# A change to a kernel

A Trainium2 kernel in Tile. Each change is traced through the code before it is run; then its result is given, and at the end why.

## The inputs

From the reference program:

~~~python
D_MODEL = 2048
BATCH = 1
SEQ = 256
DEPTH = 2
N_MIXERS = 2
N_ATTN_LAYERS = (DEPTH + N_MIXERS - 1) // N_MIXERS
N_RNN_LAYERS = DEPTH // N_MIXERS
GRID_W = 64
ROPE_THETA = 10000.0
HEAD_DIM = 128
N_Q_HEADS = D_MODEL // HEAD_DIM
N_KV_HEADS = 4
GQA_GROUP = N_Q_HEADS // N_KV_HEADS
Q_BLOCK = 128
ROPE_AXIS_DIM = HEAD_DIM // 2
ROPE_FREQS = ROPE_AXIS_DIM // 2
QKV_DIM = (N_Q_HEADS + 2 * N_KV_HEADS) * HEAD_DIM
D_RNN = D_MODEL
RNN_BLOCK_W = 256
RNN_BLOCKS = D_RNN // RNN_BLOCK_W
CONV_W = 4
CONV_LEFT = 2
CONV_RIGHT = CONV_W - 1 - CONV_LEFT
LRU_C = 8.0
D_FF = -(-8 * D_MODEL // (3 * 256)) * 256
EPS = 1e-6
kernel_name = "hybrid_axial_gqa_rglru_encoder"
_drawn_inputs = setup_inputs
def setup_inputs(seed: int = 0) -> dict:
    key = jax.random.key(seed)
    ks = jax.random.split(key, 24)
    f32 = jnp.float32
    def nrm(k, shape, fan_in):
        return jax.random.normal(k, shape, f32) * (fan_in ** -0.5)
    def small(k, shape, scale=0.01):
        return jax.random.normal(k, shape, f32) * scale
    u = jax.random.uniform(ks[15], (N_RNN_LAYERS, 2, D_RNN), f32, minval=0.9, maxval=0.999)
    s_lam = u ** (1.0 / LRU_C)
    rnn_lambda = jnp.log(s_lam) - jnp.log1p(-s_lam)
    return {
        "x": jax.random.normal(ks[0], (BATCH, SEQ, D_MODEL), f32),
        "norm_mix": 1.0 + small(ks[1], (DEPTH, D_MODEL), 0.02),
        "norm_ffn": 1.0 + small(ks[2], (DEPTH, D_MODEL), 0.02),
        "attn_w_qkv": nrm(ks[3], (N_ATTN_LAYERS, D_MODEL, QKV_DIM), D_MODEL),
        "attn_q_gain": 1.0 + small(ks[4], (N_ATTN_LAYERS, HEAD_DIM), 0.02),
        "attn_k_gain": 1.0 + small(ks[5], (N_ATTN_LAYERS, HEAD_DIM), 0.02),
        "attn_w_o": nrm(ks[6], (N_ATTN_LAYERS, N_Q_HEADS * HEAD_DIM, D_MODEL), N_Q_HEADS * HEAD_DIM),
        "rnn_w_in": nrm(ks[7], (N_RNN_LAYERS, D_MODEL, 2 * D_RNN), D_MODEL),
        "rnn_conv_w": nrm(ks[8], (N_RNN_LAYERS, CONV_W, D_RNN), CONV_W),
        "rnn_conv_b": small(ks[9], (N_RNN_LAYERS, D_RNN)),
        "rnn_w_a": nrm(ks[10], (N_RNN_LAYERS, 2, RNN_BLOCKS, RNN_BLOCK_W, RNN_BLOCK_W), RNN_BLOCK_W),
        "rnn_b_a": small(ks[11], (N_RNN_LAYERS, 2, D_RNN)),
        "rnn_w_i": nrm(ks[12], (N_RNN_LAYERS, 2, RNN_BLOCKS, RNN_BLOCK_W, RNN_BLOCK_W), RNN_BLOCK_W),
        "rnn_b_i": small(ks[13], (N_RNN_LAYERS, 2, D_RNN)),
        "rnn_lambda": rnn_lambda,
        "rnn_w_out": nrm(ks[14], (N_RNN_LAYERS, D_RNN, D_MODEL), D_RNN),
        "ffn_w_gate": nrm(ks[16], (DEPTH, D_MODEL, D_FF), D_MODEL),
        "ffn_w_up": nrm(ks[17], (DEPTH, D_MODEL, D_FF), D_MODEL),
        "ffn_w_down": nrm(ks[18], (DEPTH, D_FF, D_MODEL), D_FF),
    }
def setup_inputs(seed=0):
    import zlib
    import numpy as np
    out = dict(_drawn_inputs(seed))
    spreads = {}
    factors = {'norm_mix': 3.765,
     'norm_ffn': 2.669,
     'attn_q_gain': 8.0,
     'attn_k_gain': 8.0,
     'rnn_b_a': 44.938,
     'rnn_b_i': 32.626,
     'rnn_conv_b': 3.228}
    for name, (base, spread) in spreads.items():
        noise = np.random.default_rng([zlib.crc32(name.encode()), seed]).standard_normal(out[name].shape)
        drawn = base * np.exp(spread * noise) if base else spread * noise
        out[name] = __import__('jax').numpy.asarray(drawn.astype(out[name].dtype))
    for name, factor in factors.items():
        out[name] = (out[name] * factor).astype(out[name].dtype)
    return out
~~~

## The kernel

This version passes the check below. Lines that stand in the diff are not repeated here, as marked.

~~~python
from contextlib import ExitStack
from functools import partial
import numpy as np
import concourse.bacc as bacc
import concourse.bass as bass
import concourse.tile as tile
from concourse import mybir
from concourse._compat import with_exitstack
from concourse.bass_utils import run_bass_kernel_spmd
F32 = mybir.dt.float32
F32R = mybir.dt.float32r
AF = mybir.ActivationFunctionType
ALU = mybir.AluOpType
AX = mybir.AxisListType
P = 128
S = 256
D = 2048
KT = D // P
NQ = 16
NKV = 4
GROUP = NQ // NKV
NBLK = 8
# ... lines 23 to 36 stand in the diff
LATE = ((10, 23, 15, 13), (5, 15, 17, 9))
GATE_BUFS = 4
WHEN = (18, 25, 32, 39, 42, 46, 50, 54, 58, 60, 62, 64, 66, 70, 74)
WHEN_LAST = (5, 9, 13, 17, 19, 20, 21, 24, 24, 25, 26, 27, 33, 39, 39)
PK = {}
_o = 0
for _n, _w in (
    ("norm_mix", 32), ("gains", 2), ("norm_ffn", 32), ("conv_w", 64), ("conv_b", 16),
    ("b_a", 32), ("b_i", 32), ("lam", 32),
):
    PK[_n] = _o
    _o += _w
PKW = _o
PK0 = 34
AXES = [64 * a + 32 * h + f for h in range(2) for a in range(2) for f in range(32)]
@with_exitstack
def trunk(ctx, tc, w, out):
    nc = tc.nc
    act, dve, pool, pe, sync = nc.scalar, nc.vector, nc.gpsimd, nc.tensor, nc.sync
    cst = ctx.enter_context(tc.tile_pool(name="cst", bufs=1))
    wp = ctx.enter_context(tc.tile_pool(name="wp", bufs=3))
    xp = ctx.enter_context(tc.tile_pool(name="xp", bufs=16))
    tp = ctx.enter_context(tc.tile_pool(name="tp", bufs=2))
    scope = [tp]
    ps_a = ctx.enter_context(tc.tile_pool(name="ps_a", bufs=4, space=bass.MemoryType.PSUM))
    ps_m = ctx.enter_context(tc.tile_pool(name="ps_m", bufs=4, space=bass.MemoryType.PSUM))
    uid = [0]
    def nm(s):
        uid[0] += 1
        return f"{s}_{uid[0]}"
    def tmp(tag, shape=(P, S), dt=F32, bufs=2):
        pl = tp if tag in COMMON else scope[-1]
        return pl.tile(list(shape), dt, tag=tag, name=nm(tag), bufs=bufs)
    newest = {}
    def follow(i, j):
        tc.add_manual_dep(
            i.ins, j.ins.name,
# ... lines 74 to 127 stand in the diff
        waiting.append((clock[0] + delay, fn))
    def step():
        clock[0] += 1
        due = [i for i, (t, _) in enumerate(waiting) if t <= clock[0]]
        if due:
            waiting.pop(due[0])[1]()
    def flush():
        while waiting:
# ... lines 136 to 149 stand in the diff
                else:
                    pe.matmul(acc, w, xs[k], start=(k == 0), stop=stop)
                if n % 2:
                    step()
# ... lines 154 to 190 stand in the diff
        dve.tensor_tensor(t, acc[:, :S], t, ALU.add)
        return t
# ... lines 193 to 213 stand in the diff
    class Norm:
# ... lines 215 to 251 stand in the diff
        t = tmp("rsq_t" if shape[1] == S else "rsq_s", shape)
        table_act(t, v, AF.Ln)
        table_act(r, t, AF.Exp, scale=-0.5)
        dve.tensor_tensor(t, v, r, ALU.mult)
# ... lines 256 to 266 stand in the diff
            follow(i, prev[0])
        prev[0] = i
    def table_act(*a, **k):
        table_op(act.activation(*a, **k))
    def ln_exp_tables():
        table_op(act.preload_act_table_set("natural_log_exp_and_others"))
    ln_exp_tables()
    n0 = Norm("norm_mix", 0)
# ... lines 275 to 295 stand in the diff
            act.activation(t, src, AF.Copy, scale=gq)
        for src in (rope_c, rope_s):
# ... lines 298 to 305 stand in the diff
            dve.tensor_scalar(dg[:, a * P : (a + 1) * P], ident, ebt[:, a : a + 1], None, ALU.mult)
        dve.tensor_scalar(ms, ms, 1.0 / D, EPS, ALU.mult, ALU.add)
        r_t.append(rsqrt(ms, "rt0"))
        keys_values()
        pst = ps_m.tile([P, 2 * S], F32, tag="pm", name=nm("pm"))
        for a in range(2):
            sl = slice(a * P, a * P + P)
            pe.matmul(pst[:, sl], ones, dg[:, sl], start=True, stop=True)
# ... lines 314 to 320 stand in the diff
    def rope_sum(y, tabs, dst, eng=pool):
        c, s = tabs
        b = tmp("hb")
        for i in range(2):
            j = 1 - i
            eng.tensor_tensor(b[64 * j : 64 * j + 64], y[64 * i : 64 * i + 64], s[64 * i : 64 * i + 64], ALU.mult)
        eng.tensor_tensor(dst, y, c, ALU.mult)
        eng.tensor_tensor(dst, dst, b, ALU.add)
    def key(h, acc):
        y = evac(acc, "hy")
        sq = tmp("hsq" if h < 2 else "hq")
        act.activation(sq, y, AF.Square)
        pair = tmp("pr", (P, 2, S)) if h % 2 == 0 else None
        kf.extend([pair[:, i, :] for i in range(2)] if pair is not None else [])
        rope_sum(y, rope[1], kf[h], dve if h < 2 else pool)
        def stage():
            pst = ps_m.tile([P, 2 * S], F32, tag="pm", name=nm("pm"))
            pe.matmul(pst[:, :S], ones, sq, start=True, stop=True)
            v = tmp("fg")
            dve.scalar_tensor_tensor(v, pst[:, :S], 1.0 / P, eb, ALU.mult, ALU.add)
            dve.tensor_tensor(kf[h], kf[h], rsqrt(v, "fu"), ALU.mult)
            split(kT[h], kf[h])
        later(KEYS[h], stage)
# ... lines 344 to 352 stand in the diff
        t = evac(acc, "hy")
        def stage():
            pst = ps_m.tile([P, 2 * S], F32, tag="pm", name=nm("pm"))
            for a in range(2):
                pe.transpose(pst[:, a * P : (a + 1) * P], t[:, a * P : (a + 1) * P], ident)
            for a in range(2):
                src, r = pst[:, a * P : (a + 1) * P], r_t[0][:, a : a + 1]
                act.activation(vt[h][:, 0, a, :], src, AF.Copy, scale=r)
                dve.scalar_tensor_tensor(vt[h][:, 1, a, :], src, r, vt[h][:, 0, a, :].bitcast(F32), ALU.mult, ALU.subtract)
        later(VALUE, stage)
    for h in range(NKV):
        value(h, project(n0.xs))
    sync.dma_start(out=pk[:, PK0:], in_=w["pk"][:, PK0:])
    def attend(h, acc, dst):
        late = h >= NQ - 1
        eng = dve if late else pool
        d_sum, d_sc, d_turn, d_val = LATE[h - NQ] if h >= NQ - 2 else USUAL
        g = h // GROUP
        y = evac(acc, "hy")
        q = tmp("hq")
        rope_sum(y, rope[0], q, eng)
        qs = tmp("qs", (P, 2 * S), F32R)
        split(qs, q)
        ms = tmp("ms", (P, 2))
        def sums():
            yt = ps_m.tile([P, 2, P], F32, tag="pm", name=nm("pm"))
            for a in range(2):
                pe.transpose(yt[:, a, :], y[:, a * P : (a + 1) * P], ident)
            for a in range(2):
                act.activation(yt[:, a, :], yt[:, a, :], AF.Square, accum_out=ms[:, a : a + 1])
        def scores():
            sc = ps_m.tile([P, 2, S], F32, tag="pm", name=nm("pm"))
            for a in range(2):
                three(sc[:, a, :], qs[:, a * P : (a + 1) * P], qs[:, S + a * P : S + (a + 1) * P], kT[g], True, True)
            v = tmp("hv2", (P, 2))
            dve.scalar_tensor_tensor(v, ms, 1.0 / P, ebt, ALU.mult, ALU.add)
            f = rsqrt(v, "hf2")
            mx = tmp("mx", (P, 2))
            dve.tensor_reduce(mx, sc, AX.X, ALU.max, negate=True)
            dve.tensor_tensor(mx, mx, f, ALU.mult)
            pr = tmp("pr", (P, 2, S))
            sm = tmp("sm", (P, 2))
            for a in range(2):
                o = slice(a, a + 1)
                table_act(pr[:, a, :], sc[:, a, :], AF.Exp, bias=mx[:, o], scale=f[:, o], accum_out=sm[:, o])
            rs = tmp("rs", (P, 2))
            dve.reciprocal(rs, sm)
            for a in range(2):
                eng.tensor_scalar(pr[:, a, :], pr[:, a, :], rs[:, a : a + 1], 1.0, ALU.mult, ALU.mult)
            def turn():
                pt = ps_m.tile([P, 2, S], F32, tag="pm", name=nm("pm"))
                for b in range(2):
                    for a in range(2):
                        pe.transpose(pt[:, b, a * P : (a + 1) * P], pr[:, a, b * P : (b + 1) * P], ident)
                pT = [tmp(f"pT{b}", (P, 2 * S), F32R) for b in range(2)]
                for b in range(2):
                    act.copy(pT[b][:, :S], pt[:, b, :])
                    dve.tensor_tensor(pT[b][:, S:], pt[:, b, :], pT[b][:, :S].bitcast(F32), ALU.subtract)
                def values():
                    po = ps_m.tile([P, 2 * S], F32, tag="pm", name=nm("pm"))
                    for b in range(2):
                        three(po[:, :S], vt[g][:, 0, b, :], vt[g][:, 1, b, :], pT[b], b == 0, b == 1)
                    split(dst, po[:, :S])
                later(d_val, values)
# ... lines 417 to 425 stand in the diff
    ncs = cst.tile([P, 32], F32, tag="ncs", name="ncs")
    def decay_constants():
        lam = pk[:, PK["lam"] : PK["lam"] + 32]
        e, s, s2, q = (tmp(f"lr{i}", (P, 32), bufs=1) for i in range(4))
        dve.tensor_scalar(s, lam, -1.0, None, ALU.mult)
        dve.tensor_tensor(e, lam, s, ALU.max)
        table_act(e, e, AF.Exp, scale=-1.0)
        dve.tensor_scalar(s2, e, 2.0, None, ALU.add)
        dve.reciprocal(s2, s2)
        dve.tensor_tensor(e, e, s2, ALU.mult)
        dve.tensor_tensor(s2, e, e, ALU.mult)
        dve.tensor_scalar(q, s2, 2.0 / 15.0, 2.0 / 13.0, ALU.mult, ALU.add)
        for d in (11, 9, 7, 5, 3, 1):
            dve.tensor_tensor(q, q, s2, ALU.mult)
            dve.tensor_scalar(q, q, 2.0 / d, None, ALU.add)
        dve.tensor_tensor(q, q, e, ALU.mult)
        dve.scalar_tensor_tensor(q, s, 0.0, q, ALU.max, ALU.add)
        dve.tensor_scalar(cs, q, LRU_C, None, ALU.mult)
        dve.tensor_scalar(ncs, q, -LRU_C, None, ALU.mult)
    def end_attention():
        decay_constants()
        at.close()
# ... lines 448 to 495 stand in the diff
            o = xc if k == 3 else run
            dve.scalar_tensor_tensor(o, b[:, k : k + S], col("conv_w", KT * k + ct), run, ALU.mult, ALU.add)
        xs = tmp("xs", (P, 2 * S), F32R, bufs=4)
# ... lines 499 to 508 stand in the diff
        if n >= 4 * NBLK:
            return
        b, g = divmod(n, 4)
        lo = tmp("glo", (P, 4, P), F32R, bufs=GATE_BUFS)
        hi = tmp("ghi", (P, 4, P), F32R, bufs=GATE_BUFS)
        raw = tmp("graw", (P, 4, P), bufs=2)
        sync.dma_start(out=raw, in_=w["w_gates"][b, :, 4 * g : 4 * g + 4, :])
        act.copy(hi, raw)
        pool.tensor_tensor(lo, raw, hi[:].bitcast(F32), ALU.subtract)
        gate_w[n] = hi, lo
    class Block:
        def __init__(self, b):
            self.b = b
            self.eng = pool if b < NBLK - 1 else dve
            self.xcs, self.ys = [], []
            self.gate, self.th, self.hs = {}, {}, {}
        def gelu(self):
            for y in self.ys:
                table_act(y, y, AF.Gelu_apprx_tanh)
        def gates(self, g):
            b = self.b
            hi, lo = gate_w.pop(4 * b + g)
            pst = ps_m.tile([P, 2 * S], F32, tag="pm", name=nm("pm"))
            for j in range(2):
                o = pst[:, j * S : (j + 1) * S]
                for k in range(2):
                    m = 2 * k + j
                    x = self.xcs[k][1]
                    three(o, hi[:, m, :], lo[:, m, :], x, k == 0, k == 1)
            load_gates(4 * b + g + GATE_BUFS)
            for j in range(2):
                bias = col("b_a" if g < 2 else "b_i", (g % 2) * KT + 2 * b + j)
                sg = tmp(f"sg{g}")
                table_act(sg, pst[:, j * S : (j + 1) * S], AF.Sigmoid, bias=bias)
                if g >= 2:
                    pool.tensor_tensor(sg, sg, self.xcs[j][0], ALU.mult)
                else:
                    self.th[g, j] = pst[:, j * S : (j + 1) * S]
                    c = g * KT + 2 * b + j
                    table_act(self.th[g, j], sg, AF.Tanh, scale=cs[:, c : c + 1])
                self.gate[g, j] = sg
        def decay(self, d, j):
            a, th, c = self.gate[d, j], self.th[d, j], d * KT + 2 * self.b + j
            table_act(a, a, AF.Exp, scale=ncs[:, c : c + 1])
            q = tmp("sq", bufs=4)
            act.activation(q, a, AF.Square)
            dve.scalar_tensor_tensor(th, q, 1.0, th, ALU.add, ALU.mult)
        def scan(self, d, j):
            a, th = self.gate[d, j], self.th[d, j]
            table_act(th, th, AF.Sqrt)
            dve.tensor_tensor(th, th, self.gate[2 + d, j], ALU.mult)
            h = tmp("h", bufs=4)
            if d == 0:
                dve.tensor_tensor_scan(h, a, th, 0.0, ALU.mult, ALU.add)
            else:
                dve.tensor_tensor_scan(h[:, ::-1], a[:, ::-1], th[:, ::-1], 0.0, ALU.mult, ALU.add)
                self.eng.tensor_tensor(self.hs[j], self.hs[j], h, ALU.add)
            self.hs.setdefault(j, h)
        def finish(self, j):
# ... lines 568 to 574 stand in the diff
        blk, nxt = nxt, Block(b + 1) if b + 1 < NBLK else None
        if blk:
            work = [partial(blk.gates, g) for g in range(4)]
            work += [partial(blk.decay, *u) for u in units]
            work += [partial(blk.scan, *u) for u in units]
            work += [blk.gelu] + [partial(blk.finish, j) for j in range(2)]
            when = WHEN if nxt else WHEN_LAST
# ... lines 582 to 588 stand in the diff
        if blk:
            blk.ys = [gelu_branch(2 * b + i) for i in range(2)]
    def end_recurrence():
        rt.close()
# ... lines 593 to 602 stand in the diff
    f = np.float32
    nf = P // 4
    freqs = f(10000.0) ** (-np.arange(nf, dtype=f) / f(nf))
    p = np.array(AXES)
    t = np.arange(S)
    axis, half, fr = p // 64, (p % 64) // 32, freqs[p % 32]
    pos = np.where(axis[:, None] == 0, (t // GRID_W)[None, :], (t % GRID_W)[None, :]).astype(f)
    ang = pos * fr[:, None]
    sgn = np.where(half == 0, f(1.0), f(-1.0))[:, None]
    eye = np.eye(P, dtype=f)
    return np.ascontiguousarray(np.concatenate([np.cos(ang), np.sin(ang) * sgn, eye], 1).astype(f))
def kernel(**inp):
    inp = {k: np.asarray(v) for k, v in inp.items()}
    pk = np.concatenate(
        [
            _feat(inp["norm_mix"]), np.stack([inp["attn_q_gain"][0], inp["attn_k_gain"][0]], 1)[AXES],
            _feat(inp["norm_ffn"]), _feat(inp["rnn_conv_w"][0]),
            _feat(inp["rnn_conv_b"][0]), _feat(inp["rnn_b_a"][0]), _feat(inp["rnn_b_i"][0]),
            _feat(inp["rnn_lambda"][0]),
        ],
        1,
    )
    w_qkv = inp["attn_w_qkv"][0]
    heads = np.arange((NQ + NKV) * P).reshape(-1, P)[:, AXES].reshape(-1)
    w_qk, w_v = w_qkv[:, heads], w_qkv[:, (NQ + NKV) * P :]
    w_k = w_qk[:, NQ * P :].reshape(4, 4, P, 2, 2, P).transpose(0, 3, 2, 4, 1, 5)
    w_k = np.ascontiguousarray(w_k).reshape(8, P, HALF, P)
    arr = {
        "x": np.ascontiguousarray(inp["x"][0].reshape(S, KT, P).transpose(2, 1, 0)),
        "xt": np.ascontiguousarray(inp["x"][0].reshape(2, P, D).transpose(1, 0, 2)),
        "pk": np.ascontiguousarray(pk),
# ... lines 634 to 659 stand in the diff
~~~

## The check

Each version is built for the chip and then run in the instruction-level simulator with its race detector on. The run must end, and the outputs must be finite and agree with the reference within bounds. A version can fail by a data race, a semaphore race, a deadlock, NaN or inf, wrong values, a read of memory that it has not written, or a refusal by the build. The simulator fills memory that was never written with NaN and refuses most reads of bytes that still belong to an earlier tile. Tile gives a tile its slot at its first write; tiles of one tag take their slots in the order in which the code first writes them, while other ready work may be reordered; a deadlock over slots is found when the kernel is built.

## Change 1, to the kernel above

~~~diff
--- before.py
+++ after.py
@@ -23,14 +23,18 @@
 DFF = 5632
 PARTS = [16, 14, 14]
 HALF = 8
-COMMON = {"ss", "sq", "nv", "nr", "rsq_t", "fg", "fu"}
+CHUNK = HALF * P
+WIDE = 512
+NW = D // WIDE
+COMMON = {"nsq", "ssq", "nm", "nr", "rsq_s"}
 EPS = 1e-6
 LRU_C = 8.0
 GRID_W = 64
-FRONT = 4
 WARM = 11
 FIRST = 17
 NORM = 9
+TURN = 8
+SPREAD = 22
 KEYS = (24, 26, 30, 36)
 VALUE = 21
 USUAL = (17, 22, 17, 7)
@@ -74,54 +78,60 @@
             mybir.DependencyInfo(mybir.DependencyClass.NoSync, mybir.DependencyReason.DATA),
             reason="order",
         )
-    def load_half(src, n, pieces=1, then=None):
-        raw = wp.tile([P, HALF, P], F32, tag="raw", name=nm("raw"), bufs=5)
-        hi = wp.tile([P, HALF, P], F32R, tag="hi", name=nm("hi"), bufs=5)
-        lo = wp.tile([P, HALF, P], F32R, tag="lo", name=nm("lo"), bufs=5)
-        newest["load"] = sync.dma_start(out=raw[:, :n, :], in_=src[:, :n, :])
+    def load_half(src, pieces=1, then=None):
+        raw = wp.tile([P, CHUNK], F32, tag="raw", name=nm("raw"), bufs=5)
+        hi = wp.tile([P, CHUNK], F32R, tag="hi", name=nm("hi"), bufs=5)
+        lo = wp.tile([P, CHUNK], F32R, tag="lo", name=nm("lo"), bufs=5)
+        newest["load"] = sync.dma_start(out=raw.rearrange("p (a b) -> p a b", a=src.shape[1]), in_=src)
         for i in range(pieces):
-            sl = slice(i * n // pieces, (i + 1) * n // pieces)
+            sl = slice(i * CHUNK // pieces, (i + 1) * CHUNK // pieces)
             if i == pieces - 1 and then:
                 then()
-            newest["cast"] = act.copy(hi[:, sl, :], raw[:, sl, :])
-            dve.tensor_tensor(lo[:, sl, :], raw[:, sl, :], hi[:, sl, :].bitcast(F32), ALU.subtract)
-        return [(hi[:, i, :], lo[:, i, :]) for i in range(n)]
-    def halves(src, kt):
-        return [(src[:, a : min(a + HALF, kt), :], min(HALF, kt - a)) for a in range(0, kt, HALF)]
+            newest["cast"] = act.copy(hi[:, sl], raw[:, sl])
+            dve.tensor_tensor(lo[:, sl], raw[:, sl], hi[:, sl].bitcast(F32), ALU.subtract)
+        return hi, lo
+    def halves(src):
+        return [src[:, a : a + HALF, :] for a in range(0, KT, HALF)]
+    def pairs(src):
+        return [src[c] for c in range(src.shape[0])]
     def out_order(src):
-        both = [halves(src[j], KT) for j in range(KT)]
-        return [both[j][i] for i in range(2) for j in range(FRONT)] + sum(both[FRONT:], [])
+        groups = [pairs(src[g]) for g in range(NW)]
+        return groups[0][:-1] + groups[1][:-1] + groups[0][-1:] + groups[1][-1:] + sum(groups[2:], [])
     def ffn_order(l):
-        at = np.cumsum([0] + PARTS)
-        units = [sum((halves(w[f"w_{m}{l}"][i], KT) for m in ("gate", "up")), []) for i in range(at[-1])]
+        at = np.cumsum([0] + PARTS) // 2
+        units = [pairs(w[f"w_gu{l}"][i]) for i in range(at[-1])]
         seq = units[: at[1]]
-        for p, n in enumerate(PARTS):
+        for p in range(len(PARTS)):
             more = units[at[p + 1] : at[p + 2]] if p + 1 < len(PARTS) else []
-            seq += more[:1] + [halves(w[f"w_down{l}_{p}"][j], n) for j in range(KT)] + more[1:]
+            seq += more[:1] + [pairs(w[f"w_down{l}_{p}"][g]) for g in range(NW)] + more[1:]
         return sum(seq, [])
-    order = [(w["w_k"][i], HALF) for i in range(2 * KT // 4)]
-    order += sum((halves(w["w_qv"][h % 20], KT) for h in range(NQ, NQ + 20)), [])
+    order = [w["w_k"][i] for i in range(2 * KT // 4)]
+    order += sum((halves(w["w_qv"][h % 20]) for h in range(NQ, NQ + 20)), [])
     order += out_order(w["w_o"]) + ffn_order(0)
     for b in range(-1, NBLK):
         xin = range(2 * b + 2, 2 * b + 4) if b + 1 < NBLK else []
         yin = range(KT + 2 * b, KT + 2 * b + 2) if b >= 0 else []
-        order += sum((halves(w["w_in"][c], KT) for c in (*xin, *yin)), [])
+        both = [halves(w["w_in"][c]) for c in (*xin, *yin)]
+        order += sum(zip(*both), ()) if b < 0 else sum(both, [])
     order += out_order(w["w_out"]) + ffn_order(1)
     taken = [0]
     def half():
         n = taken[0]
         taken[0] += 1
         if n == 0:
-            return load_half(*order[n], 2, partial(load_x, 0, 4))
+            return load_half(order[n], 2, partial(load_x, 0, 4))
         if n < KT // 2 and n % 2 == 0:
             load_x(2 * n, 4)
         if n == KT // 2 - 2:
             load_tables()
         if n == KT // 2:
-            follow(sync.dma_start(out=x_tok, in_=w["xt"]), newest["load"])
+            follow(sync.dma_start(out=x_tm, in_=w["xt"]), newest["load"])
         if KT // 2 < n < KT // 2 + 3:
             token_squares(n - KT // 2 - 1)
-        return load_half(*order[n])
+        return load_half(order[n])
+    def narrow():
+        hi, lo = half()
+        return [(hi[:, i * P : (i + 1) * P], lo[:, i * P : (i + 1) * P]) for i in range(HALF)]
     clock = [0]
     waiting = []
     def later(delay, fn):
@@ -136,14 +146,11 @@
             waiting.pop(0)[1]()
     def new_acc():
         return ps_a.tile([P, 2 * S], F32, tag="acc", name=nm("acc"))
-    PAIRS = ((0, 0), (0, 1), (1, 0), (1, 1))
-    WIDE_FIRST = ((0, 0), (1, 0), (0, 1), (1, 1))
     TURNED = ((0, 0), (0, 1), (1, 1), (1, 0))
-    turn = [PAIRS]
     def blocks(acc, wt, xs, k0, total=KT):
         for i in range(0, len(wt), 2):
             last = k0 + i + 2 == total
-            for n, (j, part) in enumerate(turn[0]):
+            for n, (j, part) in enumerate(TURNED):
                 k, w, stop = k0 + i + j, wt[i + j][part], last and n == 3
                 if part:
                     pe.matmul(acc[:, S:], w, xs[k][:, :S], start=False, stop=stop)
@@ -154,37 +161,55 @@
     def project(xs):
         acc = new_acc()
         for k0 in range(0, len(xs), HALF):
-            blocks(acc, half(), xs, k0, len(xs))
+            blocks(acc, narrow(), xs, k0, len(xs))
         return acc
     def three(o, hi, lo, x, start, stop):
         pe.matmul(o, hi, x[:, :S], start=start, stop=False)
         pe.matmul(o, hi, x[:, S:], start=False, stop=False)
         pe.matmul(o, lo, x[:, :S], start=False, stop=stop)
-    def project_sum(xs):
-        bank = new_acc()
-        acc = bank[:, :S]
-        for k0 in range(0, len(xs), HALF):
-            for k, (hi, lo) in enumerate(half(), k0):
-                three(acc, hi, lo, xs[k], k == 0, k == len(xs) - 1)
+    def project_sums(xs, n):
+        banks = [new_acc() for _ in range(n)]
+        for k0 in range(0, KT, HALF):
+            for bank in banks:
+                for k, (hi, lo) in enumerate(narrow(), k0):
+                    three(bank[:, :S], hi, lo, xs[k], k == 0, k == KT - 1)
+                    step()
+        return [(bank[:, :S], bank[:, S:]) for bank in banks]
+    def wide(accs, xs, k0, total):
+        hi, lo = half()
+        for j in range(CHUNK // WIDE):
+            k = k0 + j
+            wh, wl = (t[:, j * WIDE : (j + 1) * WIDE] for t in (hi, lo))
+            for a in range(2):
+                xh, xl = xs[k][:, a * P : (a + 1) * P], xs[k][:, S + a * P : S + (a + 1) * P]
+                pe.matmul(accs[a], xh, wh, start=k == 0, stop=False)
+                pe.matmul(accs[a], xl, wh, start=False, stop=False)
                 step()
-        return acc, bank[:, S:]
+                pe.matmul(accs[a], xh, wl, start=False, stop=k == total - 1)
+                step()
+    def wide_project(xs, total):
+        accs = [new_acc() for _ in range(2)]
+        for k0 in range(0, total, 2):
+            wide(accs, xs, k0, total)
+        return accs
+    def add_residual(g, accs, norm):
+        for a in range(2):
+            o = x_tm[:, a, g * WIDE : (g + 1) * WIDE]
+            dve.tensor_tensor(o, o, accs[a], ALU.add)
+        if norm is not None:
+            norm.add(g)
     def output(xs, ready, norm, close):
-        accs = [new_acc() for _ in range(FRONT)]
-        for acc in accs:
-            blocks(acc, half(), xs, 0)
-        late = [half() for j in range(2)]
-        for acc, wt in zip(accs, late):
-            blocks(acc, wt[: ready - HALF], xs, HALF)
+        front = [[new_acc() for _ in range(2)] for _ in range(2)]
+        for accs in front:
+            for k0 in range(0, ready, 2):
+                wide(accs, xs, k0, KT)
         flush()
         close()
-        for j in range(KT):
-            if j < 2:
-                blocks(accs[j], late[j][ready - HALF :], xs, ready)
-            elif j < FRONT:
-                blocks(accs[j], half(), xs, HALF)
-            acc = accs[j] if j < FRONT else project(xs)
-            add_residual(j, acc, norm)
-        norm.finish_later()
+        for g in range(NW):
+            if g < 2:
+                wide(front[g], xs, ready, KT)
+            add_residual(g, front[g] if g < 2 else wide_project(xs, KT), norm)
+        norm.finish()
     def evac(acc, tag):
         t = tmp(tag, bufs=3 if tag == "hy" else 2)
         act.copy(t, acc[:, S:])
@@ -193,21 +218,21 @@
     def split(dst, src):
         dve.tensor_copy(dst[:, :S], src)
         dve.tensor_tensor(dst[:, S:], src, dst[:, :S].bitcast(F32), ALU.subtract)
-    xq = [cst.tile([P, 4, S], F32, tag=f"x{k}", name=f"x{k}") for k in range(KT // 4)]
-    x_sb = [xq[k // 4][:, k % 4, :] for k in range(KT)]
+    x_tm = cst.tile([P, 2, D], F32, tag="x", name="x")
+    ident = cst.tile([P, P], F32, tag="ident", name="ident")
     pk = cst.tile([P, PKW], F32, tag="pk", name="pk")
     at = ctx.enter_context(ExitStack())
     ap = at.enter_context(tc.tile_pool(name="ap", bufs=2))
     scope.append(ap)
-    cn = ap.tile([P, 2 * S + P], F32, tag="cn", name="cn", bufs=1)
+    xq = [ap.tile([P, 4, S], F32, tag=f"xq{k}", name=f"xq{k}", bufs=1) for k in range(KT // 4)]
+    cn = ap.tile([P, 2 * S], F32, tag="cn", name="cn", bufs=1)
     ones = cst.tile([P, P], F32, tag="ones", name="ones")
     act.dma_start(out=pk[:, :PK0], in_=w["pk"][:, :PK0])
     pool.memset(ones, 1.0)
     idle = ps_m.tile([P, P], F32, tag="pm", name=nm("pm"))
     for i in range(WARM):
         pe.matmul(idle, ones, ones, start=True, stop=True)
-    rope_c, rope_s = cn[:, :S], cn[:, S : 2 * S]
-    ident = cn[:, 2 * S :]
+    rope_c, rope_s = cn[:, :S], cn[:, S:]
     def col(name, i):
         o = PK[name] + i
         return pk[:, o : o + 1]
@@ -215,37 +240,47 @@
         def __init__(self, gname, gofs):
             self.g = (gname, gofs)
             self.xs = []
-            self.ss = tmp("ss", bufs=1)
-        def add(self, k):
-            self.scale(k)
-            self.square(k, pool)
-        def scale(self, k, eng=act):
+            self.ss = tmp("ssq", (P, 2, NW))
+        def scale(self, src):
+            k = len(self.xs)
             g = col(self.g[0], self.g[1] + k)
             t = xp.tile([P, 2 * S], F32R, tag="xg", name=nm("xg"), bufs=16)
-            if eng is act:
-                act.activation(t[:, :S], x_sb[k], AF.Copy, scale=g)
-            else:
-                eng.tensor_scalar(t[:, :S], x_sb[k], g, 1.0, ALU.mult, ALU.mult)
-            dve.scalar_tensor_tensor(t[:, S:], x_sb[k], g, t[:, :S].bitcast(F32), ALU.mult, ALU.subtract)
+            act.activation(t[:, :S], src, AF.Copy, scale=g)
+            dve.scalar_tensor_tensor(t[:, S:], src, g, t[:, :S].bitcast(F32), ALU.mult, ALU.subtract)
             self.xs.append(t)
-        def square(self, k, eng):
-            sq = self.ss if k == 0 else tmp("sq", bufs=4)
-            if eng is act:
-                act.activation(sq, x_sb[k], AF.Square)
-            else:
-                eng.tensor_tensor(sq, x_sb[k], x_sb[k], ALU.mult)
-            if k:
-                pool.tensor_tensor(self.ss, self.ss, sq, ALU.add)
-        def finish_later(self):
-            later(NORM, self.finish)
+        def square(self, g, a):
+            sq = tmp("nsq", (P, WIDE))
+            o = x_tm[:, a, g * WIDE : (g + 1) * WIDE]
+            return act.activation(sq, o, AF.Square, accum_out=self.ss[:, a, g : g + 1])
+        def add(self, g):
+            later(TURN, partial(self.turn, g))
+            for a in range(2):
+                self.square(g, a)
+        def turn(self, g):
+            for i in range(2):
+                pst = ps_m.tile([P, 2, S], F32, tag="pm", name=nm("pm"))
+                for j in range(2):
+                    c = g * WIDE + (2 * i + j) * P
+                    for a in range(2):
+                        pe.transpose(pst[:, j, a * P : (a + 1) * P], x_tm[:, a, c : c + P], ident)
+                for j in range(2):
+                    self.scale(pst[:, j, :])
+        def mean(self):
+            ms = tmp("nm", (P, 2))
+            dve.tensor_reduce(ms, self.ss, AX.X, ALU.add)
+            return ms
         def finish(self):
-            pst = ps_m.tile([P, 2 * S], F32, tag="pm", name=nm("pm"))
+            ms = self.mean()
+            dve.tensor_scalar(ms, ms, 1.0 / D, EPS, ALU.mult, ALU.add)
+            self.r = rsqrt(ms, "nr")
+        def spread(self):
+            dg, pst = tmp("dg", bufs=1), ps_m.tile([P, 2 * S], F32, tag="pm", name=nm("pm"))
             for a in range(2):
                 sl = slice(a * P, a * P + P)
-                pe.matmul(pst[:, sl], ones, self.ss[:, sl], start=True, stop=True)
-            self.v = tmp("nv", bufs=1)
-            dve.tensor_scalar(self.v, pst[:, :S], 1.0 / D, EPS, ALU.mult, ALU.add)
-            self.r = rsqrt(self.v, "nr")
+                dve.tensor_scalar(dg[:, sl], ident, self.r[:, a : a + 1], None, ALU.mult)
+                pe.matmul(pst[:, sl], ones, dg[:, sl], start=True, stop=True)
+            self.row = tmp("row", bufs=1)
+            act.copy(self.row, pst[:, :S])
     def rsqrt(v, tag):
         shape = v.shape
         r = tmp(tag, shape)
@@ -256,11 +291,6 @@
         dve.scalar_tensor_tensor(t, t, -0.5, r, ALU.mult, ALU.mult)
         dve.scalar_tensor_tensor(r, t, 1.5, r, ALU.add, ALU.mult)
         return r
-    def add_residual(j, acc, norm):
-        dve.tensor_tensor(x_sb[j], x_sb[j], acc[:, :S], ALU.add)
-        dve.tensor_tensor(x_sb[j], x_sb[j], acc[:, S:], ALU.add)
-        if norm is not None:
-            norm.add(j)
     prev = [None]
     def table_op(i):
         if prev[0] is not None:
@@ -275,21 +305,19 @@
     def load_x(k0, n):
         a = k0 % 4
         sync.dma_start(out=xq[k0 // 4][:, a : a + n, :], in_=w["x"][:, k0 : k0 + n, :])
-        for k in range(k0, k0 + n):
-            n0.scale(k)
+        for k in range(n):
+            n0.scale(xq[k0 // 4][:, a + k, :])
     eb = ap.tile([P, S], F32, tag="eb", name="eb", bufs=1)
     ebt = ap.tile([P, 2], F32, tag="ebt", name="ebt", bufs=1)
-    msq = ap.tile([P, 2, 2], F32, tag="msq", name="msq", bufs=1)
     gq = ap.tile([P, 1], F32, tag="gq", name="gq", bufs=1)
     rope = []
     r_t = []
-    x_tok = ap.tile([P, 2, D], F32, tag="kv", name="x_tok", bufs=1)
     def token_squares(a):
-        for i in range(2):
-            t = x_tok[:, a, i * D // 2 : (i + 1) * D // 2]
-            follow(act.activation(t, t, AF.Square, accum_out=msq[:, a, i : i + 1]), newest["cast"])
+        for g in range(NW):
+            follow(n0.square(g, a), newest["cast"])
     def load_tables():
-        sync.dma_start(out=cn, in_=w["cn"])
+        sync.dma_start(out=cn, in_=w["cn"][:, : 2 * S])
+        sync.dma_start(out=ident, in_=w["cn"][:, 2 * S :])
         dve.tensor_scalar(gq, col("gains", 0), float(P) ** -0.5, None, ALU.mult)
         tabs = [ap.tile([P, S], F32, tag=f"rope{k}", name=f"rope{k}", bufs=1) for k in range(2)]
         for t, src in zip(tabs, (rope_c, rope_s)):
@@ -298,8 +326,7 @@
             act.activation(src, src, AF.Copy, scale=col("gains", 1))
         rope.extend([tabs, (rope_c, rope_s)])
     def first_rms():
-        ms = tmp("ms0", (P, 2), bufs=1)
-        dve.tensor_tensor(ms, msq[:, :, 0], msq[:, :, 1], ALU.add)
+        ms = n0.mean()
         dve.tensor_scalar(ebt, ms, EPS / D, EPS * EPS, ALU.mult, ALU.add)
         dg = eb
         for a in range(2):
@@ -314,7 +341,7 @@
         act.copy(eb, pst[:, :S])
     k_acc = [new_acc() for _ in range(NKV)]
     for i in range(2 * KT // 4):
-        wt = half()
+        wt = narrow()
         for j in range(2):
             blocks(k_acc[2 * (i % 2) + j], wt[4 * j : 4 * j + 4], n0.xs, 4 * (i // 2))
     later(FIRST, first_rms)
@@ -344,9 +371,9 @@
     kf = []
     kT, vt = [], []
     def keys_values():
-        kv = ap.tile([P, 2 * NKV, 2 * S], F32R, tag="kv", name="kv", bufs=1)
-        kT.extend(kv[:, h, :] for h in range(NKV))
-        vt.extend(kv[:, NKV + h, :].rearrange("p (a b d) -> p a b d", a=2, b=2) for h in range(NKV))
+        kv = [ap.tile([P, 2, 2 * S], F32R, tag=f"xq{k}", name=f"kv{k}", bufs=1) for k in range(KT // 4)]
+        kT.extend(kv[h // 2][:, h % 2, :] for h in range(NKV))
+        vt.extend(kv[2 + h // 2][:, h % 2, :].rearrange("p (a b d) -> p a b d", a=2, b=2) for h in range(NKV))
     for h in range(NKV):
         key(h, k_acc[h])
     def value(h, acc):
@@ -417,9 +444,11 @@
             later(d_turn, turn)
         later(d_sum, sums)
         later(d_sc, scores)
-    def act_tile():
-        return xp.tile([P, 2 * S], F32R, tag="act", name=nm("act"), bufs=18)
-    o_t = [act_tile() for _ in range(NQ)]
+    def act_pair():
+        return xp.tile([P, 2, 2 * S], F32R, tag="act", name=nm("act"), bufs=9)
+    def act_tiles(n):
+        return [t[:, i, :] for t in [act_pair() for _ in range(n // 2)] for i in range(2)]
+    o_t = act_tiles(NQ)
     for h in range(NQ):
         attend(h, project(n0.xs), o_t[h])
     cs = cst.tile([P, 32], F32, tag="cs", name="cs")
@@ -448,48 +477,54 @@
         scope.pop()
     nf = Norm("norm_ffn", 0)
     output(o_t, KT - 2, nf, end_attention)
-    def ffn(l, norm, nxt):
-        turn[0] = (WIDE_FIRST, TURNED)[l]
-        def unit(i):
-            g = evac(project(norm.xs), "fg")
-            dve.tensor_tensor(g, g, norm.r, ALU.mult)
-            table_act(g, g, AF.Silu)
-            pool.tensor_tensor(g, g, norm.r, ALU.mult)
-            u = evac(project(norm.xs), "fu")
-            dve.tensor_tensor(u, u, g, ALU.mult)
-            h = act_tile()
-            split(h, u)
-            return h
-        bounds = np.cumsum([0] + PARTS)
-        hid = [unit(i) for i in range(PARTS[0])]
-        for p, n in enumerate(PARTS):
+    def ffn(norm, nxt):
+        ft = ExitStack()
+        scope.append(ft.enter_context(tc.tile_pool(name="fp", bufs=2)))
+        def unit():
+            accs = wide_project(norm.xs, KT)
+            h, t = tmp("fh", (P, 2, S)), act_pair()
+            for a in range(2):
+                r = norm.r[:, a : a + 1]
+                sg = tmp("fs")
+                table_act(sg, accs[a][:, :S], AF.Silu, scale=r)
+                dve.scalar_tensor_tensor(h[:, a, :], accs[a][:, S:], r, sg, ALU.mult, ALU.mult)
+            def turn():
+                pst = ps_m.tile([P, 2, S], F32, tag="pm", name=nm("pm"))
+                for j in range(2):
+                    for a in range(2):
+                        pe.transpose(pst[:, j, a * P : (a + 1) * P], h[:, a, j * P : (j + 1) * P], ident)
+                act.copy(t[:, :, :S], pst)
+                dve.tensor_tensor(t[:, :, S:], pst, t[:, :, :S].bitcast(F32), ALU.subtract)
+            later(TURN, turn)
+            return [t[:, 0, :], t[:, 1, :]]
+        hid = sum((unit() for _ in range(PARTS[0] // 2)), [])
+        for p in range(len(PARTS)):
             last = p == len(PARTS) - 1
             cur = hid
-            hid = [] if last else [unit(bounds[p + 1])]
-            for j in range(KT):
-                if last and j == KT - 1:
-                    dve.tensor_tensor(x_sb[j], x_sb[j], project_sum(cur)[0], ALU.add)
-                    if nxt is not None:
-                        nxt.add(j)
-                else:
-                    add_residual(j, project(cur), nxt if last else None)
+            hid = [] if last else unit()
+            for g in range(NW):
+                add_residual(g, wide_project(cur, PARTS[p]), nxt if last else None)
                 if last and nxt is None:
-                    sync.dma_start(out=out[:, j, :], in_=x_sb[j])
+                    sl = slice(g * WIDE, (g + 1) * WIDE)
+                    for a in range(2):
+                        sync.dma_start(out=out[:, a, sl], in_=x_tm[:, a, sl])
             if not last:
-                hid += [unit(i) for i in range(bounds[p + 1] + 1, bounds[p + 2])]
-        turn[0] = PAIRS
+                hid += sum((unit() for _ in range(PARTS[p + 1] // 2 - 1)), [])
         if nxt is not None:
-            nxt.finish_later()
+            nxt.finish()
+        scope.pop()
+        ft.close()
     nr = Norm("norm_mix", KT)
-    ffn(0, nf, nr)
+    ffn(nf, nr)
     rt = ctx.enter_context(ExitStack())
     scope.append(rt.enter_context(tc.tile_pool(name="rp", bufs=2)))
-    def conv_branch(ct):
-        acc, run = project_sum(nr.xs)
+    later(SPREAD, nr.spread)
+    def conv_branch(ct, bank):
+        acc, run = bank
         b = tmp("cb", (P, S + 4))
         pool.memset(b[:, 0:2], 0.0)
         pool.memset(b[:, S + 2 : S + 4], 0.0)
-        dve.tensor_tensor(b[:, 2 : S + 2], acc, nr.r, ALU.mult)
+        dve.tensor_tensor(b[:, 2 : S + 2], acc, nr.row, ALU.mult)
         xc = tmp("xc", bufs=4)
         act.activation(run, b[:, 0:S], AF.Identity, bias=col("conv_b", ct), scale=col("conv_w", ct))
         for k in range(1, 4):
@@ -499,10 +534,10 @@
         split(xs, xc)
         return xc, xs
     def gelu_branch(ct):
-        acc, y = project_sum(nr.xs)
+        acc, y = project_sums(nr.xs, 1)[0]
         if ct >= KT - 2:
             y = tmp("gl")
-        dve.tensor_tensor(y, acc, nr.r, ALU.mult)
+        dve.tensor_tensor(y, acc, nr.row, ALU.mult)
         return y
     gate_w = {}
     def load_gates(n):
@@ -568,7 +603,7 @@
             y = self.ys[j]
             dve.tensor_tensor(y, self.hs[j], y, ALU.mult)
             split(g_t[2 * self.b + j], y)
-    g_t = [act_tile() for _ in range(KT)]
+    g_t = act_tiles(KT)
     units = [(d, j) for j in range(2) for d in range(2)]
     blk = nxt = None
     for b in range(-1, NBLK):
@@ -582,7 +617,10 @@
             for t, fn in zip(when, work):
                 later(t, fn)
         if nxt:
-            nxt.xcs = [conv_branch(2 * b + 2 + i) for i in range(2)]
+            banks = [] if blk else project_sums(nr.xs, 2)
+            nxt.xcs = [
+                conv_branch(2 * b + 2 + i, banks[i] if banks else project_sums(nr.xs, 1)[0]) for i in range(2)
+            ]
             if not blk:
                 for g in range(GATE_BUFS):
                     load_gates(g)
@@ -593,10 +631,13 @@
         scope.pop()
     nf = Norm("norm_ffn", KT)
     output(g_t, KT - 2, nf, end_recurrence)
-    ffn(1, nf, None)
+    ffn(nf, None)
 def _tiles(a):
     k, n = a.shape
     return np.ascontiguousarray(a.reshape(k // P, P, n // P, P).transpose(2, 1, 0, 3))
+def _wide(a):
+    k, n = a.shape
+    return np.ascontiguousarray(a.reshape(k // (2 * P), 2, P, n // WIDE, WIDE).transpose(3, 0, 2, 1, 4))
 def _feat(a):
     return a.reshape(-1, P).T
 def _consts():
@@ -634,26 +675,26 @@
         "cn": _consts(),
         "w_qv": _tiles(np.concatenate([w_qk[:, : NQ * P], w_v], 1)),
         "w_k": w_k,
-        "w_o": _tiles(inp["attn_w_o"][0]),
+        "w_o": _wide(inp["attn_w_o"][0]),
         "w_in": _tiles(inp["rnn_w_in"][0]),
-        "w_out": _tiles(inp["rnn_w_out"][0]),
+        "w_out": _wide(inp["rnn_w_out"][0]),
     }
     gates = np.concatenate([inp["rnn_w_a"][0], inp["rnn_w_i"][0]], 0)
     gates = gates.reshape(4, NBLK, 2, P, 2, P).transpose(1, 3, 0, 2, 4, 5)
     arr["w_gates"] = np.ascontiguousarray(gates).reshape(NBLK, P, 16, P)
     for l in range(2):
-        arr[f"w_gate{l}"] = _tiles(inp["ffn_w_gate"][l])
-        arr[f"w_up{l}"] = _tiles(inp["ffn_w_up"][l])
+        both = np.stack([inp[f"ffn_w_{m}"][l].reshape(D, -1, S) for m in ("gate", "up")], 2)
+        arr[f"w_gu{l}"] = _wide(both.reshape(D, -1))
         r0 = 0
         for p, n in enumerate(PARTS):
-            arr[f"w_down{l}_{p}"] = _tiles(inp["ffn_w_down"][l][r0 * P : (r0 + n) * P])
+            arr[f"w_down{l}_{p}"] = _wide(inp["ffn_w_down"][l][r0 * P : (r0 + n) * P])
             r0 += n
     nc = bacc.Bacc("TRN2", target_bir_lowering=False, num_devices=1)
     w = {n: nc.dram_tensor(f"in_{n}_dram", a.shape, F32, kind="ExternalInput").ap() for n, a in arr.items()}
-    out = nc.dram_tensor("out_0_dram", (P, KT, S), F32, kind="ExternalOutput").ap()
+    out = nc.dram_tensor("out_0_dram", (P, 2, D), F32, kind="ExternalOutput").ap()
     with tile.TileContext(nc, schedule_with_timeline_sim=True) as tc:
         with tc.manual_schedule(engines={mybir.EngineType.PE}):
             trunk(tc, w, out)
     r = run_bass_kernel_spmd(nc, [{f"in_{n}_dram": a for n, a in arr.items()}], core_ids=[0])
     got = np.asarray(r.results[0]["out_0_dram"])
-    return np.ascontiguousarray(got.transpose(2, 1, 0)).reshape(1, S, D)
+    return np.ascontiguousarray(got.transpose(1, 0, 2)).reshape(1, S, D)
~~~

### Trace

1. The hunks, in order.
 - Constants: `CHUNK` 1024, `WIDE` 512, `NW` 4, a new `COMMON`, `TURN` 8, `SPREAD` 22.
 - `load_half`: flat [P, 1024] raw/hi/lo, bufs 5. `pairs` and new orders for w_o, w_out, the FFN and w_in. `half` and `narrow`.
 - `blocks` always uses `TURNED`. New `project_sums`, `wide`, `wide_project`, `add_residual`, `output`.
 - Residual `x_tm` [P, 2, D] and `ident` in `cst`; `xq` and `cn` in `ap`.
 - `Norm`: squares into `ssq`, transposes in `turn`, `mean`, `spread`.
 - `load_x`, `token_squares`, `load_tables`, `first_rms`.
 - `keys_values` on tags `xq{k}`; `act_pair` [P, 2, 512], bufs 9.
 - `ffn` with pool `fp`; `conv_branch` and `gelu_branch` with `nr.row`; host layouts and output shape.

2. Weight shapes. `_wide` gives [n/512, k/256, P, 2, 512], so `src[c]` is [P, 2, 512] and `a=src.shape[1]` is 2 with b = 512. Narrow sources are [P, 8, 128], so a = 8 and b = 128. Both fill 1024 columns. `raw.rearrange` is called on the tile itself; the printed lines show it only on a slice, and whether a tile accepts it directly is not shown.

3. Does the load order match consumption? `output` with ready = 14 takes 7 chunks of group 0, 7 of group 1, then the last of each, then groups 2 and 3; `out_order` lists exactly that. FFN: `at` = [0, 8, 15, 22]. The kernel runs 8 units, then per part one unit, four down groups and 6 more units, as `more[:1]`, downs, `more[1:]` do. Down parts have 8, 7, 7 chunks. For w_in at b = -1, `zip(*both)` alternates the two columns per half, and `project_sums(…, 2)` loops banks inside k0. List += tuple is legal Python. At b = 0, 3 and 7 the whole columns go conv, conv, gelu, gelu as listed, b = 7 having no conv. The orders agree.

4. Accumulation flags. In `wide` only `xh, wh` at k = 0 has start, over the full 512 columns of its own bank; stop falls at k = total - 1. The front groups end at k = 13 and resume at 14, where start is False. `TURNED` begins with (0, 0), so the full-bank hi product starts the bank before any `acc[:, S:]` add. The Trainium skill's PSUM page says first_mm clears the bits of the whole 2 KiB bank; each `acc` fills one bank, so no neighbour is cleared.

5. PSUM slots. `output` holds 2 × 2 = 4 of `ps_a`. Block 6's `ys` sit in two of those banks until `finish` at 74, which is 10 steps into trip b = 7 (trip 6 has 64), before `output`. Block 7 moves its ys to `gl`. Group 2 reuses group 0's banks after `add_residual`. A `turn` takes two of the four `ps_m`, and `flush()` has emptied the earlier stages. No PE instruction needs a later PE instruction here.

6. Are `xs` entries appended and written before use? `turn(0)` is queued at g = 0 in `output`; group 1 then has two k, 4 steps each, so 8 steps, and it fires at the last. `turn(1)` and `turn(2)` fire in groups 2 and 3. `turn(3)` fires after k = 1 of the first unit, and xs[12] is read at k = 12. `scale` takes k from `len(self.xs)`, and the turns run in g order, so gains line up. For `nr`, `turn(3)` fires at step 8, the last step of bank 0's first half; xs[12] comes in the second half.

7. Is `nr.row` set before `conv_branch`? `project_sums(nr.xs, 2)` makes 32 steps and `spread` is due at 22, with only one other item waiting. `nr.r` was made by `finish()` beforehand. `dg` times `ones` gives each token's r on every partition, copied to `row` in the `rp` pool. Set in time.

8. First norm. `x_tm` is loaded at n = 8, columns squared at n = 9 and n = 10. A half has 8 steps, and FIRST counts from the start of n = 8, so n = 10 begins after step 16 and `first_rms` fires at 17. All eight `ss` columns have writers before `mean`. One step of margin, yet sufficient. `ident` is loaded at n = 6.

9. Can `kv` on tag `xq{k}` overwrite live x? A `kv` tile is 2 × 512 × 4 = 4096 bytes, equal to `xq` [P, 4, S]. The xq readers are only `n0.scale`, issued by n = 6; the residual no longer uses them. The slot's release waits for those reads. Keys occupy tiles 0 and 1, values 2 and 3.

10. `act` slots: 9 pairs. `o_t` has 8; unit 0 takes the ninth; unit 1 waits for `o_t` pair 0, whose last PE read is in `output`, earlier. Between parts 8 + 1 = 9 are live, then 7 + 1. `g_t` follows in the order of b. The last unit's `turn` of a part fires within 8 steps of the next product, before its k = 12 read.

11. Attention into `output`: head 13's values come 48 steps after its `attend` (the delays are 22 + 17 + 7 = 46, and two steps are lost because `step` pops one entry), 32 of them in projections 14 and 15; the remaining 16 precede k = 13 at step 52. Heads 14 and 15 finish by `flush()`. For the recurrence, WHEN_LAST ends at 39, 7 steps into `output`; only k = 14 and 15 need it, after the flush.

12. Pools. `rsq_t`, `fg`, `fu`, `sq` move to the scoped pool; their users run while that scope is live. Nothing of `fp` is pending at `ft.close()`: `nr.turn(3)` uses `ps_m`, `xg`, `x_tm`. Common tags shrink from about 14 KiB to about 4; scoped pools gain about 6, so space does not grow. The four `nr`/`ssq` norms on two slots have their older tiles dead.

13. Operands and math. `scalar_tensor_tensor` with `accs[a][:, S:]` has one PSUM tensor input, as the Trainium skill's PSUM page demands, and so does `scale` on `pst`. Writes to PSUM are 4-byte. `silu(gate·r)·up·r` equals the old product. Columns pair 256 gate and 256 up per unit, and `h` chunk j lands at hidden row 256i + 128j, matching w_down. The output transpose (1, 0, 2) restores token a·128 + p.

14. Weighing. The riskiest new access is the read of `ss` in `mean` at step 17, closed by the squares issued when n = 10 is taken after step 16. The remaining doubt is `raw.rearrange` on a tile. The forecast is a pass.

Verdict before the run: it passes the check (chance of passing: 83 in 100).

### Result

The version passed the check. It also gave the right result on a Trainium2 chip.

## Why change 1 passed

A near version was refused by the build:

~~~text
ValueError: Not enough space for pool "ap" with 69 kb per partition, max_allocated=0 in MemoryType.SB. There was 51.375 kb per partition left
  Pool allocated at kernel.py:225
  line 693, in kernel: trunk(tc, w, out)
~~~

From that version to this one (the hunks that bear on the fault; 4 others are left out):

~~~diff
--- before.py
+++ after.py
@@ -27,5 +27,5 @@
 WIDE = 512
 NW = D // WIDE
-COMMON = {"nsq", "fs", "fh", "ssq", "nm", "nr", "rsq_s"}
+COMMON = {"nsq", "ssq", "nm", "nr", "rsq_s"}
 EPS = 1e-6
 LRU_C = 8.0
@@ -372,7 +372,7 @@
     kT, vt = [], []
     def keys_values():
-        kv = ap.tile([P, 2 * NKV, 2 * S], F32R, tag="kv", name="kv", bufs=1)
-        kT.extend(kv[:, h, :] for h in range(NKV))
-        vt.extend(kv[:, NKV + h, :].rearrange("p (a b d) -> p a b d", a=2, b=2) for h in range(NKV))
+        kv = [ap.tile([P, 2, 2 * S], F32R, tag=f"xq{k}", name=f"kv{k}", bufs=1) for k in range(KT // 4)]
+        kT.extend(kv[h // 2][:, h % 2, :] for h in range(NKV))
+        vt.extend(kv[2 + h // 2][:, h % 2, :].rearrange("p (a b d) -> p a b d", a=2, b=2) for h in range(NKV))
     for h in range(NKV):
         key(h, k_acc[h])
@@ -479,6 +479,8 @@
     output(o_t, KT - 2, nf, end_attention)
     def ffn(norm, nxt):
+        ft = ExitStack()
+        scope.append(ft.enter_context(tc.tile_pool(name="fp", bufs=2)))
         def unit():
-            accs = wide_project(norm.xs)
+            accs = wide_project(norm.xs, KT)
             h, t = tmp("fh", (P, 2, S)), act_pair()
             for a in range(2):
@@ -511,4 +513,6 @@
         if nxt is not None:
             nxt.finish()
+        scope.pop()
+        ft.close()
     nr = Norm("norm_mix", KT)
     ffn(nf, nr)
~~~

It holds because the front pools now leave room for "ap". In the near version `kv` was a fresh [P, 8, 512] tile of 16 KiB beside the four `xq` tiles of 4 KiB each, and the pool asked for 69 kb with 51.375 left. Here `tag=f"xq{k}"` puts four kv tiles of 4096 bytes on the x slots, so the demand falls to about 53 kb. That alone still exceeds 51.375. Taking `fs` and `fh` out of `COMMON` and giving `ffn` the scoped pool "fp" frees 2 + 4 = 6 KiB of "tp", which makes about 57.375 available. The second step alone would leave 69 against 57.375, so both are needed; the margin is about 4.4 KiB. `fs` and `fh` now live in "fp", opened in `ffn` after `close()` has ended "ap".

The sharing is safe because the residual moved to `x_tm`. The last readers of an `xq` tile are the `n0.scale` calls, issued by n = 6, and Tile holds the slot until they are done.

The message settles the space fault only. The near version also called `wide_project(norm.xs)` without a total. The body it called is not printed; if it took `len(xs)` as the loop bound, then at the first unit, with `turn(3)` still queued and `xs` holding 12 tiles, k = 12 to 15 would have been dropped (inferred, not run). `total` removes that risk.

The trace in hindsight. The forecast was right. Steps 9 and 12 decided it: the reuse of the xq slots, and the comparison of pool sizes with the passing kernel. Step 12's 14, 4 and 6 KiB recount correctly, but it did not show the thin margin of about 4.4 KiB.

Step 3, "per part one unit, four down groups and 6 more units": this holds for parts 0 and 1 only; the last part has four down groups and no units. Step 11, "ends at 39, 7 steps into `output`": `step` pops one entry, so the second 39 runs at 40, 8 steps in, still before the flush. Step 12, "The four `nr`/`ssq` norms": four norms take an `ssq` tile, but only three take an `nr` tile, since `n0` puts its factor in `rt0`; the two slots suffice all the same.

The pass settles step 2's doubt whether `raw.rearrange` works on a tile.

To carry over. When a change moves tiles between long-lived and scoped pools, add up each pool that is open at the same time, and check that a tile sharing a tag with `bufs=1` comes after the last reader of the old one. Where a list is filled by delayed work, check that no loop bound uses its current length.
